# A change to a kernel

A Trainium2 kernel in Tile. Each change is traced through the code before it is run; then its result is given, and at the end why.

## The inputs

From the reference program:

~~~python
D_MODEL = 1024
BATCH = 1
SEQ = 1024
DEPTH = 1
HEAD_DIM = 64
BRANCH_WIDTH = D_MODEL // 2
A_GROUPS = ((128, 1), (512, 4), (2048, 16))
A_HEADS = BRANCH_WIDTH // HEAD_DIM
B_HEADS = BRANCH_WIDTH // HEAD_DIM
B_KV_HEADS = B_HEADS // 4
M_HEADS = 4
M_HEAD_DIM = BRANCH_WIDTH // M_HEADS
N_MEM = 256
GRID_W = 64
ROPE_THETA = 10000.0
Q_BLOCK = 128
NORM_EPS = 1e-6
NEG_INF = -1e30
N_BRANCHES = 3
A_QKV = 3 * len(A_GROUPS) * A_HEADS * HEAD_DIM
B_Q = B_HEADS * HEAD_DIM
B_KV = B_KV_HEADS * HEAD_DIM
M_Q = M_HEADS * M_HEAD_DIM
SPLIT_SIZES = (A_QKV, B_Q, B_KV, B_KV, M_Q, BRANCH_WIDTH, BRANCH_WIDTH, BRANCH_WIDTH, N_BRANCHES * D_MODEL)
IN_WIDTH = A_QKV + B_Q + 2 * B_KV + M_Q + 3 * BRANCH_WIDTH + N_BRANCHES * D_MODEL
kernel_name = 'hybrid_dilated_axial_memory_block'
_drawn_inputs = setup_inputs
def setup_inputs(seed: int = 0) -> dict:
    key = jax.random.key(seed)
    ks = jax.random.split(key, 16)
    nrm = jax.random.normal
    f32 = jnp.float32
    return {
        'x': nrm(ks[0], (BATCH, SEQ, D_MODEL), f32),
        'mem': nrm(ks[1], (BATCH, N_MEM, D_MODEL), f32),
        'g_pre': 1.0 + 0.05 * nrm(ks[2], (DEPTH, D_MODEL), f32),
        'w_in': nrm(ks[3], (DEPTH, D_MODEL, IN_WIDTH), f32) * D_MODEL ** -0.5,
        'b_merge': 0.1 * nrm(ks[4], (DEPTH, N_BRANCHES * D_MODEL), f32),
        'q_norm': 1.0 + 0.05 * nrm(ks[5], (DEPTH, HEAD_DIM), f32),
        'k_norm': 1.0 + 0.05 * nrm(ks[6], (DEPTH, HEAD_DIM), f32),
        'g_mem': 1.0 + 0.05 * nrm(ks[7], (DEPTH, D_MODEL), f32),
        'w_mem_kv': nrm(ks[8], (DEPTH, D_MODEL, 2 * M_Q), f32) * D_MODEL ** -0.5,
        'w_br_a': nrm(ks[9], (DEPTH, BRANCH_WIDTH, D_MODEL), f32) * BRANCH_WIDTH ** -0.5,
        'w_br_b': nrm(ks[10], (DEPTH, BRANCH_WIDTH, D_MODEL), f32) * BRANCH_WIDTH ** -0.5,
        'w_br_m': nrm(ks[11], (DEPTH, BRANCH_WIDTH, D_MODEL), f32) * BRANCH_WIDTH ** -0.5,
        'w_out': nrm(ks[12], (DEPTH, D_MODEL, D_MODEL), f32) * D_MODEL ** -0.5,
        'g_post': 1.0 + 0.05 * nrm(ks[13], (DEPTH, D_MODEL), f32),
    }
def setup_inputs(seed=0):
    import zlib
    import numpy as np
    out = dict(_drawn_inputs(seed))
    spreads = {}
    factors = {'q_norm': 10.486, 'k_norm': 3.782, 'g_mem': 8.0, 'w_br_a': 5.11}
    for name, (base, spread) in spreads.items():
        noise = np.random.default_rng([zlib.crc32(name.encode()), seed]).standard_normal(out[name].shape)
        drawn = base * np.exp(spread * noise) if base else spread * noise
        out[name] = __import__('jax').numpy.asarray(drawn.astype(out[name].dtype))
    for name, factor in factors.items():
        out[name] = (out[name] * factor).astype(out[name].dtype)
    return out
~~~

## The kernel

This version passes the check below. Parts that the changes do not touch are left out, as marked.

~~~python
from contextlib import ExitStack
import numpy as np
import concourse.bass as bass
import concourse.tile as tile
from concourse import mybir
from concourse._compat import with_exitstack
F32 = mybir.dt.float32
R = mybir.dt.float32r
AF = mybir.ActivationFunctionType
OP = mybir.AluOpType
AX = mybir.AxisListType
D = 1024
# ... lines 13 to 25 left out
def block(ctx: ExitStack, tc: tile.TileContext, x, xT, memT, cst, msk, bcst, tabA, gpost,
          wu, wv, wb, wmem, wbr, wout, out):
    nc = tc.nc
    V, A, G, PE = nc.vector, nc.scalar, nc.gpsimd, nc.tensor
# ... lines 30 to 68 left out
    V.tensor_scalar(hbm, hbm, 0.5, None, op0=OP.mult)
    def split(dst_h, dst_l, src):
        A.activation(dst_h, src, AF.Copy)
        V.tensor_tensor(dst_l, src, dst_h.bitcast(F32), op=OP.subtract)
# ... lines 73 to 237 left out
        for T in range(n):
# ... lines 239 to 242 left out
        for T in range(n):
# ... lines 244 to 304 left out
        V.tensor_reduce(ss, t2, axis=AX.X, op=OP.add)
# ... lines 306 to 313 left out
        V.tensor_tensor(t1, t1, t2, op=OP.add)
# ... lines 315 to 403 left out
        for T in range(NT):
# ... lines 405 to 466 left out
        V.tensor_tensor(wl, raw, wh.bitcast(F32), op=OP.subtract)
# ... lines 468 to 636 left out
    with tc.tile_pool(name="ba", bufs=1, reuse_waits="tile") as ba:
# ... lines 638 to 665 left out
        def token_block(k):
# ... lines 667 to 678 left out
            _, at, subs = TOKEN_SLOTS[k]
            parts.setdefault(at, []).extend([scaled(b12, 0), scaled(b11, 0), scaled(b22, 1), scaled(b21, 1)])
            for n, f in zip(subs, (sub(0, b12, b11), sub(2, b22, b12), sub(1, b22, T[0]), sub(3, b21, T[1]))):
                parts.setdefault(n, []).append(f)
        TOKEN_SLOTS = ((1, 2, (2, 3, 3, 4)), (4, 6, (6, 6, 7, 7)), (7, 8, (8, 8, 9, 10)), (10, 12, (12, 12, 13, 13)))
# ... lines 684 to 700 left out
        def b_att():
            st = {}
            at = {}
            def row_max(i, x):
# ... lines 705 to 708 left out
                QH, _ = QQ[T]
# ... lines 710 to 759 left out
            for n in range(128 + LAG_P + 8):
# ... lines 761 to 778 left out
                elif m < 128:
# ... lines 780 to 798 left out
                elif x == 6 and n < 16:
# ... lines 800 to 834 left out
    class Rows:
        def __init__(self, nm):
            self.t = [vb.tile([P, 2, 512], F32, name=f"v{nm}{z}") for z in range(2)]
        def __getitem__(self, at):
            return self.t[at[1] // 2][:, at[1] % 2]
# ... lines 840 to 887 left out
        V.tensor_tensor(r, ps_, z, op=OP.add)
# ... lines 889 to 900 left out
        V.tensor_tensor(dst[j], ps_, vv[j], op=OP.add)
        return []
    OT = {}
    def operand(r, stage):
# ... lines 905 to 912 left out
        elif stage == 1:
# ... lines 914 to 938 left out
    PAIRS = [x for m in range(12) for x in (("rope", m), others[m])] + others[12:]
# ... lines 940 to 1001 left out
    RV, RP, RO, then = {}, {}, {}, []
    def c_add(n, u, t, ps_, z):
        r = RV[n, u, t] = kr(n == last - 1) if n < last else SF[(1 - u) * 2]
        V.tensor_tensor(r, ps_, z, op=OP.add)
    def c_fin(n, u, t, ps_=None, r=None):
        r = RV.pop((n, u, t)) if ps_ is None else r or (kr() if n < last else SF[1])
        src = r if ps_ is None else ps_
        kind, m = PAIRS[n]
        if kind != "rope":
            V.tensor_tensor(r, src, rb[:, half[t]], op=OP.mult)
            if kind == "gate":
                x = kr()
                def tanh_it():
                    A.activation(x, r, AF.Tanh, scale=0.5)
                def gate_it():
                    V.scalar_tensor_tensor(r, x, 1.0, r, op0=OP.add, op1=OP.mult)
                    nc.sync.dma_start(g2d[GATES_P[m][u]][:, half[t]], r)
                    kr_end(r, x)
                then.append([tanh_it, gate_it])
            else:
                j = pairs[m][u]
                def merge_it():
                    A.activation(r, r, AF.Tanh, scale=0.5, bias=hbm[:, j:j + 1])
                    nc.scalar.dma_start(thd[j, :, half[t]], r)
                    kr_end(r)
                then.append([merge_it])
            return
        x = kr()
        if TURNS[m][0]:
            V.tensor_tensor(x, src, tab[0][:, half[t]], op=OP.mult)
            V.tensor_tensor(r, src, tab[1][:, half[t]], op=OP.mult)
        else:
            V.scalar_tensor_tensor(x, src, -0.125, tab[0][:, half[t]], op0=OP.mult, op1=OP.mult)
            V.scalar_tensor_tensor(r, src, -0.125, tab[1][:, half[t]], op0=OP.mult, op1=OP.mult)
        RP[m, t, u] = x, r
# ... lines 1037 to 1064 left out
        V.tensor_tensor(V3[nm], V3[a], V3[b], op=op)
# ... lines 1066 to 1102 left out
    for n in range(28):
# ... lines 1104 to 1121 left out
        for stage in (2, 1, 0):
            r, at = divmod(n - 6 - (0, 2, 3)[stage], 3)
            if at == 0 and 0 <= r < 8:
# ... lines 1125 to 1127 left out
        elif n in (21, 22):
            v3_load(f"A2{n - 20}", vb.tile([P, 1024], F32, name=f"vS1{n - 21}"))
        elif n == 24:
            v3_split("A11")
            kt_load("T3", 0)
        elif n == 25:
            v3_sum("S3", "A11", "A21", OP.subtract, V3["A21"])
        elif n == 26:
# ... lines 1136 to 1150 left out
    def q_sub(nm, a, b):
        def at(x, k):
# ... lines 1153 to 1159 left out
        for k in range(2):
            G.tensor_tensor(at(nm, k), at(a, k), at(b, k), op=OP.subtract)
# ... lines 1162 to 1184 left out
    for n in range(28):
# ... lines 1186 to 1214 left out
        elif n == 15:
# ... lines 1216 to 1228 left out
    last = len(PAIRS) - 1
    BANK = {}
    TOKENS = dict(PRODUCTS)
    def pair_product(n, an):
        more = an in ("S2", "S3", "A22") or an == "S4" and n < last
        c = "X" if an in ("A11", "S2", "S3", "A22") else "Y" if an == "A12" else "W" if an == "S1" or more else "Z"
        if not more:
            BANK[n, c] = pss1()
        ah, al = [z.rearrange("p (k f) -> p k f", k=4) for z in BK[n, an]]
        for k in range(4):
            bh, bl = k_tokens(TOKENS[an], k)
            for q, (a, b) in enumerate(((ah[:, k], bh), (ah[:, k], bl), (al[:, k], bh))):
                PE.matmul(BANK[n, c], a, b, start=k == 0 and q == 0 and not more, stop=k == 3 and q == 2,
# ... lines 1242 to 1289 left out
        V.tensor_tensor(x, QB[c], x, op=OP.add)
    def keep_copy(dst, n):
        A.activation(dst, BANK[n, "X"], AF.Copy)
# ... lines 1293 to 1296 left out
    def op_load(t):
        for k in range(4):
# ... lines 1299 to 1302 left out
            elif t is hi:
# ... lines 1304 to 1359 left out
    def c_late(n):
        c_add(n, 0, 1, BANK[n, "W"], v_)
# ... lines 1362 to 1364 left out
    for n in range(last):
# ... lines 1366 to 1368 left out
        c_add(*((n - 1, 0, 1, BANK[n - 1, "W"], v_) if n else (0, 0, 0, BANK[0, "Y"], P1[0])))
# ... lines 1370 to 1372 left out
        if M <= last:
# ... lines 1374 to 1379 left out
        if two:
# ... lines 1381 to 1384 left out
            c_fin(n - 1, 0, 1)
# ... lines 1386 to 1388 left out
        if one:
            c_fin(n - 1, 1, 1)
            c_fin(n - 1, 0, 1)
        elif two:
# ... lines 1393 to 1402 left out
        elif two:
# ... lines 1404 to 1407 left out
        c_add(n, 1, 1, BANK[n, "W"], y_)
# ... lines 1409 to 1423 left out
        if M <= last:
            k_sum(M, 1)
        if n == last - 1:
            op_load(lo)
        pair_product(N, "A11")
        if not n:
            NX.extend([nq.tile([P, 2, 512], R, name="na"), nq.tile([P, 1, 512], R, name="nb")])
            kr_end(P1[0])
        P1[N] = kr(n == last - 1)
        keep_copy(P1[N], N)
        if not n:
            c_fin(n, 0, 0)
        elif two:
            c_fin(n, 0, 0, P1[n], P1[n])
        if M <= last:
            k_own(M)
        if two:
            c_fin(n - 1, 0, 0, P1[n - 1], P1[n - 1])
        pair_product(n, "A22")
        if n:
            turn_it(n - 1, 1)
        if one:
            q_product("S2")
            q_load("T3")
            if n + 3 <= last:
                k_load(n + 3, 0)
            q_product("S1")
            q_load("T4")
            q_add(n, 1, "X")
        k_block(N, "S3")
        if M <= last:
            k_sum(M, 3)
        if not n:
            q_rows(N)
            q_cross(N)
            for nm in ("T2", "T1"):
                q_load(nm)
        c_fin(n, 1, 0, BANK[n, "X"])
        if one:
            c_fin(n, 1, 1)
        if n == last - 1:
            op_load(hi)
        pair_product(n, "S4")
        turn_it(n, 0)
        if n:
            k_store(n - 1)
    n = last
    pair_product(n, "S2")
    c_late(n - 1)
    q_add(n, 1, "W")
    q_product("S3")
    keep_copy(v_, n)
    k_block(n, "A22")
    q_add(n, 1, "X")
    k_block(n, "S4")
    behind()
    y_load(1)
    y_load(0)
    op_split(lo, 0)
    op_split(lo, 1)
    pair_product(n, "S1")
    q_product("A22")
    q_product("S4")
    q_add(n, 0, "X")
    q_add(n - 1, 1, "W")
    behind()
    c_fin(n - 1, 0, 1)
    op_split(lo, 2)
    op_split(lo, 3)
    qk_first(0)
    th_load(0)
    pair_product(n, "S3")
    keep_copy(y_, n)
    behind()
    for z in range(2):
        c_fin(n - 1 + z, 0, 0, P1[n - 1 + z], P1[n - 1 + z])
    y_split(0, G)
    pair_product(n, "S4")
    behind()
    c_add(n, 1, 1, BANK[n, "W"], y_)
    qk_first(1)
    pair_product(n, "A22")
# ... lines 1506 to 1519 stand in the diff
    close(kpp)
    close(tbp)
    close(vbp)
    end_psum()
    phase_psum("ps_a", s1=2, t=4)
    cbp, cb = pool("cb", "right")
    aap, aa = pool("aa")
    with ExitStack():
        mask = aa.tile([P, 768], F32, name="mask")
        nc.sync.dma_start(mask, msk)
        vfull = aa.tile([P, 8, 2, 64], F32, name="avs")
        rows = aa.tile([64, P], F32, name="rows")
        c3 = aa.tile([P, 3, 2, 2, NT], F32, name="c3")
        pick = aa.tile([96, NT], F32, name="pick")
        each = aa.tile([96, 12], F32, name="each")
        spread = aa.tile([96, 3, 2, 64], R, name="spread")
        parts = aa.tile([P, 2, 48], R, name="parts")
        aa.tile([P, 8], F32, name="pad")
        def pickers(part):
            i96 = ident[0:96, 0:96]
            if part == 0:
                V.tensor_reduce(pick, i96.rearrange("p (x t) -> p t x", t=NT), axis=AX.X, op=OP.add)
                V.tensor_reduce(each, i96.rearrange("p (x t) -> p x t", t=NT), axis=AX.X, op=OP.add)
                V.tensor_tensor(each[:, 0:6], each[:, 0:6], each[:, 6:12], op=OP.add)
                return
            V.tensor_copy(spread.rearrange("p g h q -> p (g h) q"), each[:, 0:6, None].to_broadcast([96, 6, 64]))
        def qk_fetch(p_, g):
            d = OPS[p_, g] = {}
            for j, x in enumerate("qk"):
                d[x] = qk.tile([P, S], F32, name="a" + x, bufs=2)
                nc.sync.dma_start(d[x], qkd[j, p_, g])
        def item(p_, g):
            d, st, raws = {}, {}, {}
            hf = [slice(0, 64), slice(64, 128)]
            n = 64 if g == 2 else 192
            def place(T, h):
                return h ^ (T // 4 if g == 2 else T % 2)
            def sides(T):
                return [not x for x in edges(g, T)]
            def values():
                v = vdr[g, p_]
                if g == 2:
                    vv = v.rearrange("(u r) f -> u r f", r=16)
                    for o in range(2):
                        for h in range(2):
                            nc.sync.dma_start(vfull[hf[h ^ o], 4 * o:4 * o + 4].rearrange("p b z d -> p (b z) d"),
                                              vv[:, 8 * o:8 * o + 8, hf[h]])
                elif g == 0:
                    nc.sync.dma_start(vfull.rearrange("p b h d -> p b (h d)"), v.rearrange("(b q) f -> q b f", q=128))
                else:
                    for e in range(2):
                        nc.sync.dma_start(vfull[:, e:8:2].rearrange("p b h d -> p b (h d)"),
                                          v.rearrange("(u r) f -> u r f", r=4)[128 * e:128 * e + 128])
            def turned_values():
                v = vdr[g, p_]
                vturn = d["vt"] = aa.tile([P, 8, 64], F32, name="avt", bufs=1)
                if g == 0:
                    vb_ = v.rearrange("(b k) f -> k b f", k=64)
                    for y, t0, t1, b0, h in ((0, 1, 8, 1, 1), (0, 2, 7, 3, 0), (1, 0, 7, 2, 1), (1, 1, 6, 4, 0)):
                        m = (t1 - t0 + 1) // 2
                        nc.sync.dma_start(vturn[hf[y], t0:t1:2], vb_[:, b0:b0 + 4 * m - 3:4, hf[h]])
                else:
                    vc = v.rearrange("(u r) f -> u r f", r=4)
                    for y in range(2):
                        nc.sync.dma_start(vturn[hf[y], 1 - y:8 - y:2], vc[64 + 64 * y:128 + 64 * y, :, hf[1]])
            def value_of(T, h, side):
                y = place(T, h)
                vturn = d["vt"]
                if y == side:
                    return vturn[hf[y], T]
                return vfull[hf[y], T + (1 if side else -1), h]
            def scores(b, blocks_first=True):
                if g == 2 and b:
                    return
                if b == 0:
                    d["ops"] = OPS.pop((p_, g))
                    d["sts"] = c3[:, 2] if (p_, g) == (3, 2) else cb.tile([P, 2, 2, NT], F32, name="sts", bufs=2)
                qa, ka = d["ops"]["q"], d["ops"]["k"]
                banks = [pss1(), pss1()]
                strips, blocks = [], []
# ... lines 1600 to 1623 left out
            def soft(T):
# ... lines 1625 to 1628 left out
                for y in range(2):
# ... lines 1630 to 1633 left out
                    fp["last"] = V.tensor_tensor_reduce(src, sv[h], mask[:, m0:m0 + n], 1.0, 3.0e38, OP.add, OP.min, bias)
                    A.activation(src, src, AF.Exp, scale=-1.0, bias=bias, accum_out=sts[:, 1, h, T:T + 1])
                st[T] = pr
            def trans(b):
# ... lines 1638 to 1650 left out
                cols.sort(key=lambda x: len(x[3]))
# ... lines 1652 to 1683 left out
                                PE.matmul(ov[e][hf[h], 128 * i:128 * i + 128], vfull[:, T, h], st[T][:, :, c:c + 64],
                                          start=i == 0, stop=False)
                    for i in range(4):
                        for r in range(2):
                            for e in range(2):
                                T = 2 * i + e
                                if not sides(T)[r]:
                                    continue
                                for y in range(2):
                                    h, c = place(T, y), 128 * i + 64 * r
                                    PE.matmul(ov[e][hf[h], c:c + 64], value_of(T, h, r), st[T][hf[y], r, 320 * e:320 * e + 64],
                                              start=False, stop=i == 3 and (r == 1 or not sides(T)[1]))
                    views = []
                    for e in range(2):
                        if g == 0:
                            dst = og.rearrange("p (i e q) -> p e i q", i=4, e=2)[:, e]
                        else:
                            dst = og.rearrange("p (u r) -> p r u", r=4)[:, :, 128 * e:128 * e + 128]
                        views.append((dst, ov[e].rearrange("p (i q) -> p i q", i=4)))
                for dst, src in views:
                    A.activation(dst, src, AF.Copy)
                st.clear()
            def stats():
                sts = d["sts"]
                tp = pst()
                PE.transpose(tp[0:32, 0, :], sts.rearrange("p h s t -> p (h s t)"), ident)
                sr = cb.tile([32, 128], F32, name="sr", bufs=2)
                if g == 0:
                    A.activation(sr.rearrange("p (b a) -> p b a", b=16), tp[0:32, 0, :].rearrange("p (a b) -> p b a", b=16), AF.Copy)
                elif g == 1:
                    A.activation(sr.rearrange("p (b a) -> p b a", b=4), tp[0:32, 0, :].rearrange("p (a b) -> p b a", b=4), AF.Copy)
                else:
                    A.activation(sr, tp[0:32, 0, :], AF.Copy)
                d["sr"] = sr
            def send():
                sr = d["sr"]
                dst = std[p_, g].rearrange("s h x -> (s h) x")
                if g == 0:
                    for z in range(4):
                        nc.sync.dma_start(dst[z].rearrange("(b t a) -> t b a", b=16, t=8),
                                          sr[8 * z:8 * z + 8].rearrange("p (b a) -> p b a", b=16))
                elif g == 1:
                    for z in range(4):
                        nc.sync.dma_start(dst[z].rearrange("(e t a) -> t e a", e=4, t=8),
                                          sr[8 * z:8 * z + 8].rearrange("p (e a) -> p e a", e=4))
                else:
                    nc.sync.dma_start(dst.rearrange("z (t a) -> (z t) a", t=8), sr)
            return dict(
                key=(p_, g),
                ahead=seq[p_ * 3 + g + 2] if p_ * 3 + g + 2 < len(seq) else None,
                values=values, turned=turned_values, scores=scores, soft=soft, trans=trans, pv=pv, stats=stats, send=send)
        def plan(it, pre, nxt):
            out = []
            def combining(T):
                while todo and T == todo[0][0]:
                    todo.pop(0)[1]()
            def tokens(T):
                n = seq.index(it["key"])
                if (n, T) in ((0, 1), (0, 3)):
                    pickers(T // 2)
                if 1 <= n <= 4 and 4 <= T <= 6:
                    (lambda: b_high(n - 1, lo), lambda: b_high(n - 1, hi), lambda: b_low(n - 1))[T - 4]()
                if n in (1, 2) and T < 2 and (1, n - 1) in sum(GATES_P, ()):
                    b_gate(n - 1, half[T])
                if (n, T) in ((0, 2), (0, 6), (1, 3), (2, 3)):
                    b_load(((0, 2), (0, 6), (1, 3), (2, 3)).index((n, T)))
                if n in (8, 9) and T == 5:
                    dl_load(n - 8)
                if n in (9, 10) and 3 <= T < 6:
                    dl_high(n - 9, half[T - 3]) if T < 5 else dl_low(n - 9)
                if n == 11:
                    if T == 6:
                        DL["g"] = cb.tile([P, S], F32, name="wgt", bufs=2)
                        nc.sync.dma_start(DL["g"], g2d[0, 3])
                    if T in (2, 3):
                        j = T - 2
                        nc.sync.dma_start(rows[32 * j:32 * j + 32], std[3, j].rearrange("s h (t a) -> (s h t) a", t=NT))
            def ready():
                if pre and pre["key"][1] == 2:
                    todo.extend(zip(STEP_T[pre["key"][0] > 0], combine(pre["key"][0], [OG.pop((pre["key"][0], x)) for x in range(3)])))
# ... lines 1764 to 1779 stand in the diff
                if it:
                    it["scores"](b, first)
# ... lines 1782 to 1800 stand in the diff
                    ready()
# ... lines 1802 to 1808 stand in the diff
                combining(T)
                tokens(T)
            for b in range(4):
                out.append((lambda b=b: visit(b), SOFT + 100.0 if it else 0.5 * LAST_PAD))
                if not it:
                    out.append((lambda b=b: shares_3(b), 0.5 * LAST_PAD))
                else:
                    out += [(lambda T=T: rest(T), 0.5 * SOFT + 50.0) for T in (2 * b, 2 * b + 1)]
            return out
        def run(pieces):
            for fn, cost in pieces:
                yield cost
                fn()
        OG = {}
        def combine(p_, ogs):
            c = {}
            wgt = [None] * 3
            E = nc.sync
            def load(g):
                wgt[g] = cb.tile([P, S], F32, name="wgt", bufs=2)
                for h in range(2):
                    E.dma_start(wgt[g][h * 64:h * 64 + 64], wgd[p_, g, h:h + 1].to_broadcast([64, S]))
            def fetch():
                c["t"] = cb.tile([P, 3, 2, 16], F32, name="cpt", bufs=1)
                E.dma_start(c["t"].rearrange("p g s e -> p (g s) e"), std[p_].rearrange("g s h (i e) -> (h i) (g s) e", e=16))
            def shares():
                cpt = c["t"]
                b = pst().rearrange("p a b -> p (a b)")
                mn = b[:, 0:16]
                c["e"] = eg = b[:, 16:64].rearrange("p (g x) -> p g x", g=3)
                c["n"] = b[:, 64:112].rearrange("p (g x) -> p g x", g=3)
                V.tensor_copy(mn, cpt[:, 0, 0])
                for g in (1, 2):
                    V.tensor_tensor(mn, mn, cpt[:, g, 0], op=OP.min)
                V.tensor_tensor(eg, cpt[:, :, 0], mn[:, None, :].to_broadcast([P, 3, 16]), op=OP.subtract)
                A.activation(eg, eg, AF.Exp, scale=-1.0)
            def weights():
                cpt, eg, dn = c["t"], c["e"], c["n"]
                V.tensor_tensor(dn, eg, cpt[:, :, 1], op=OP.mult)
                ds_ = cb.tile([P, 16], F32, name="cds", bufs=2)
                V.tensor_reduce(ds_, dn.rearrange("p g x -> p x g"), axis=AX.X, op=OP.add)
                V.reciprocal(ds_, ds_)
                c["w"] = w = cb.tile([P, 3, 16], F32, name="ceg", bufs=1)
                V.scalar_tensor_tensor(w, eg, 0.5, ds_[:, None, :].to_broadcast([P, 3, 16]), op0=OP.mult, op1=OP.mult)
            def put():
                E.dma_start(wgd[p_].rearrange("g h (i e) -> (h i) g e", e=16), c["w"])
            def weigh(g, add=False):
                wv = wgt[g].rearrange("p (b a) -> p a b", b=16)
                ogv, og0 = [z.rearrange("p (a b) -> p a b", b=16) for z in (ogs[g], ogs[0])]
                if add:
                    G.tensor_tensor(og0, og0, ogv, op=OP.add)
                else:
                    G.tensor_tensor(ogv, ogv, wv, op=OP.mult)
            def gate():
                G.tensor_tensor(ogs[0], ogs[0], c["g"], op=OP.mult)
                DL[p_] = ogs[0]
            def load_gate():
                c["g"] = cb.tile([P, S], F32, name="wgt", bufs=2)
                nc.sync.dma_start(c["g"], g2d[0, p_])
            def store():
                nc.sync.dma_start(od[0, p_], ogs[0])
            return [fetch, shares, weights, put, lambda: [load(0), load(1)], lambda: weigh(0), lambda: weigh(1),
                    lambda: weigh(1, True), lambda: load(2), load_gate, lambda: weigh(2), lambda: weigh(2, True), gate] + [store] * (p_ < 2)
        todo = []
        STEP_T = (5, 1, 2, 3, 3, 6, 7, 0, 0, 3, 3, 4, 6, 3), (5, 1, 2, 3, 3, 6, 7, 0, 0, 3, 5, 6, 7, 3)
        seq = [(p_, g) for p_ in range(4) for g in range(3)]
        items = [item(*x) for x in seq] + [None]
        bop, bo = pool("bo", "right")
        OPER[1] = [[bo.tile([P, S], R, name=f"b{x}{k}") for k in range(4)] for x in "hl"]
        bo.tile([P, 16], F32, name="pad")
        DL = {}
        BG = {}
        def b_load(k):
            nc.sync.dma_start(OPER[1][1][k].bitcast(F32), od[1, k])
            BG[k] = OPER[1][1][k].bitcast(F32)
            if (1, k) in sum(GATES_P, ()):
                BG[k] = hp.tile([P, S], F32, name=f"bg{k}", tag=f"hl{6 + k}")
                nc.sync.dma_start(BG[k], g2d[1, k])
        def b_gate(k, t):
            G.tensor_tensor(BG[k][:, t], BG[k][:, t], OPER[1][1][k][:, t].bitcast(F32), op=OP.mult)
# ... lines 1889 to 1938 left out
        def shares_3(T):
# ... lines 1940 to 1951 left out
            elif T == 1:
# ... lines 1953 to 1963 left out
            elif T == 2:
# ... lines 1965 to 2028 left out
        V.scalar_tensor_tensor(l, src, 0.5, h.bitcast(F32), op0=OP.mult, op1=OP.subtract)
# ... lines 2030 to 2047 left out
    for m in range(16, 24):
# ... lines 2049 to 2054 left out
        elif m > 18:
# ... lines 2056 to 2095 left out
    def row(T, halves=None):
# ... lines 2097 to 2111 left out
    def z_evac(i, j):
# ... lines 2113 to 2117 left out
        elif i == 1:
            add(c11[j], vs[j])
            square(j, 0, c11[j], p)
        elif i == 2:
            add(vs[j], vs[j])
        elif i == 3:
            add(ws[j], vs[j])
        elif i == 4:
# ... lines 2126 to 2128 left out
        elif i == 5:
# ... lines 2130 to 2136 left out
    def z_side(i, k):
# ... lines 2138 to 2143 left out
        elif i == 1:
# ... lines 2145 to 2147 left out
        elif i == 2:
# ... lines 2149 to 2151 left out
        elif i == 3:
# ... lines 2153 to 2157 left out
        elif i == 4:
# ... lines 2159 to 2163 left out
        elif i == 5:
# ... lines 2165 to 2325 left out
~~~

## The check

Each version is built for the chip and then run in the instruction-level simulator with its race detector on. The run must end, and the outputs must be finite and agree with the reference within bounds. A version can fail by a data race, a semaphore race, a deadlock, NaN or inf, wrong values, a read of memory that it has not written, or a refusal by the build. The simulator fills memory that was never written with NaN and refuses most reads of bytes that still belong to an earlier tile. Tile gives a tile its slot at its first write; tiles of one tag take their slots in the order in which the code first writes them, while other ready work may be reordered; a deadlock over slots is found when the kernel is built. The race detector takes semaphore waits and drains, with what follows from them, as order. Queue order serves between TensorE's matmuls and transposes, except in the row-tile case below; on another engine it does not order a compute instruction's write after an earlier compute instruction's read, whatever the distance. It also counts as data races, when nothing orders them, two engines on one PSUM bank and 32-partition quadrant, reads included; two matmuls from different row tiles of one tiling mode into one bank and quadrant; and two Pool instructions in which different Q7 cores both read or both write the same 16 partitions, the cores being counted from each operand's start partition. A wait on an engine's compute instruction covers its earlier compute instructions. Most reads of SBUF or PSUM bytes last written under another tensor's name are refused, padding included.

## Change 1, to the kernel above

~~~diff
--- before.py
+++ after.py
@@ -1506,14 +1506,14 @@
     behind()
     turn_it(n - 1, 1)
     c_late(n)
+    r = RV[last, 0, 1]
+    V.tensor_tensor(r, BANK[last, "Z"], r, op=OP.add)
+    c_fin(last, 0, 1)
+    c_fin(last, 1, 1)
     for k in range(4):
         op_split(hi, k)
     y_split(1, G)
-    r = RV[last, 0, 1]
-    V.tensor_tensor(r, BANK[last, "Z"], r, op=OP.add)
     c_fin(last, 1, 0, BANK[last, "X"])
-    c_fin(last, 0, 1)
-    c_fin(last, 1, 1)
     while then:
         behind()
     close(nqp)
@@ -1764,16 +1764,16 @@
             def visit(b):
                 wide_ = [x is not None and x["key"][1] == 2 for x in (pre, it)]
                 def turning():
-                    if b < 2:
-                        at = [(pre, z) for z in range(2)] if wide_[0] else [(pre, z) for z in (2, 3)] if wide_[1] else [(pre, 2 + b)]
-                        if wide_[0] and not it:
-                            at = [at[1]]
-                        if b and any(wide_):
-                            at = []
+                    if b < 2 and wide_[0]:
+                        at = [(pre, b)] if it else []
+                    elif b < 2 and wide_[1]:
+                        at = [] if b else [(pre, 2), (pre, 3)]
+                    elif b < 2:
+                        at = [(pre, 2 + b)]
                     elif wide_[1]:
-                        at = [(it, 0)] if b == 3 and not nxt else []
+                        at = [] if nxt or b == 2 else [(it, 0), (it, 1)]
                     else:
-                        at = [(it, b - 2)]
+                        at = [(it, b - 2)] if it else []
                     return sum((x["trans"](z) for x, z in at if x), [])
                 first = not it or b == 1 or (b == 2 and it["key"][1] == 0)
                 copies = turning() if first else []
@@ -1782,19 +1782,17 @@
                 for f in copies:
                     f()
                 copies = turning() if not first else []
-                if b == 2 and pre:
+                if b == (2 if it else 0) and pre:
                     pre["pv"]()
-                if b == 1 and pre and it and not wide_[1]:
+                if b == (2 if wide_[1] else 1) and pre and it:
                     pre["stats"]()
                 if it:
-                    it["soft"](2 * b)
-                    it["soft"](2 * b + 1)
+                    for T in (range(8)[4 * b:4 * b + 4] if not nxt else (2 * b, 2 * b + 1)):
+                        it["soft"](T)
                 for f in copies:
                     f()
                 if not it:
                     return
-                if b == 0 and pre and wide_[1]:
-                    pre["stats"]()
                 if b == 2:
                     it["values"]()
                 if b == 2 and pre:
@@ -1802,7 +1800,7 @@
                 if b == 3 and it["ahead"]:
                     qk_fetch(*it["ahead"])
             def rest(T):
-                if T == 3 and pre:
+                if T == (5 if it["key"][1] == 2 else 3) and pre:
                     pre["send"]()
                 if T == 5 and it["key"][1] < 2:
                     it["turned"]()
~~~

### Trace

1. The diff, in order.
 - Hunk 1: the `r = RV[last, 0, 1]` add and `c_fin(last, 0, 1)`, `c_fin(last, 1, 1)` move ahead of `op_split(hi, k)` and `y_split(1, G)`. `c_fin(last, 1, 0, BANK[last, "X"])` now comes after them. Touches banks "Z" and "X", `SF` tiles, the `then` list.
 - Hunk 2, `turning()`: a wide (g == 2) item's two `trans` calls spread over b = 0 and 1 of the next visit. For the last item both go to its own b = 3.
 - Hunk 3: `pv` at b = 0 when `it` is None; `stats` of the item before a wide one moves from b = 0 to b = 2; the last item's `soft` runs four T per visit at b = 0 and 1. Touches the `pr` tiles, `pss1` banks, `sts`, `sr`.
 - Hunk 4: `pre["send"]()` goes to T = 5 when the current item has g == 2, else stays at T = 3. Touches DRAM `std[p_, g]`.

2. Hunk 1. Is every operand still produced before it is read? `c_late(n)` calls `c_add(n, 0, 1, BANK[n, "W"], v_)`. With n == last that sets `RV[last, 0, 1] = SF[2]` and writes it. The moved add reads `BANK[last, "Z"]` and that r, after `c_late`. `RV[last, 1, 1]` comes from the earlier `c_add(n, 1, 1, BANK[n, "W"], y_)`, so it is `SF[0]`. `c_fin(last, 1, 0, BANK[last, "X"])` takes `SF[1]`, a third tile. The VectorE instructions take at most one PSUM input each, which the Trainium skill's PSUM page allows. Whether `op_split(hi, k)` reuses bytes of these tiles is in left-out lines; nothing printed says so. For the last pair, the order of the closures in `then` changes to (0,1), (1,1), (1,0); each closure carries its own `r`, so order among them does not mix data.

3. Hunk 2, `turning()`, by cases. Does each item get every `trans` once?
 - `it` = (0,0), `pre` None: b = 0, 1 give `(None, 2+b)`, filtered by `if x`; b = 2, 3 give `(it, 0)`, `(it, 1)`.
 - `it` = (0,1): b = 0, 1 give (pre,2), (pre,3); b = 2, 3 give (it,0), (it,1).
 - `it` = (0,2), wide: b = 0 gives (pre,2), (pre,3); b = 1 gives none; b = 2, 3 with `nxt` set give none.
 - `it` = (1,0), pre wide: b = 0 gives (pre,0), b = 1 gives (pre,1), ahead of `pv` at b = 2.
 - `it` = (3,2), `nxt` None: b = 3 gives (it,0), (it,1).
 - `it` None, pre wide: b = 0, 1 give nothing, and the new `if it` guard covers b = 2, 3.
 Each `trans` appears once and before its `pv`. The order closes for all of them.

4. Hunk 3, the last item's softmax. `range(8)[4 * b:4 * b + 4]` gives T = 0..3 at b = 0, 4..7 at b = 1, and empty at b = 2 and 3. Are scores ready for T = 4..7 by b = 1? `if g == 2 and b: return` means a wide item computes all scores at b = 0, so yes. `(it, 0)` and `(it, 1)` at b = 3 find all `st[T]` filled. With `it` None the `if it:` line skips `soft`, so `it["soft"]` is not touched.

5. Could that build a slot deadlock? Soft T = 4..7 of (3,2) now come before `pre["pv"]()` at b = 2, which ends with `st.clear()`. If the `pr` tag had too few slots, soft would wait for the last readers of the earlier `pr` tiles. The tile call for `pr` (lines 1625 to 1628) and the allocation of `ov` are left out, so the count cannot be formed. This remains possible, not shown.

6. `pv` at b = 0 for `it` None: the transposes were made at b = 3 of the plan before, and `values()` of (3,2) ran at its b = 2. The `turned` load applies only to g < 2. `shares_3(0)` follows `visit(0)`; its body is partly left out. No printed line conflicts.

7. `stats` for a pre with g == 1 now runs at b = 2 of the wide item, after `pv`. Its `sts` has `bufs=2`; the wide item's own `sts` is the second buffer, and (3,2) uses `c3[:, 2]`. The next allocation is at the next item's b = 0, after this `stats`. No slot is taken early.

8. Hunk 4. Does `send` still follow `stats`? The piece order is visit(0), rest(0), rest(1), visit(1), rest(2), rest(3), visit(2), rest(4), rest(5). For a wide item, `stats` is in visit(2), so `d["sr"]` exists by rest(5). For a non-wide item `stats` is at b = 1, before rest(3). The pairing holds.

9. Who reads `std[p_, g]`, and is each read still after its `send`?
 - `fetch` reads all of `std[p_]`. It is put in `todo` by `ready()` when pre has g == 2, and its first `STEP_T` is 5. The pre's `send` is at T = 3 of that g == 0 item. The g == 1 block was sent at T = 5 of the wide item before. In order.
 - `tokens(T)` has, under `n == 11`: `if T in (2, 3): j = T - 2` and `nc.sync.dma_start(rows[32 * j:32 * j + 32], std[3, j]...)`. At T = 2 it reads `std[3, 0]`; at T = 3 it reads `std[3, 1]`.

10. The T = 3 read by hand. `seq[11]` is (3, 2), so `it["key"][1] == 2`, and pre is (3, 1). Its `send` writes `std[3, 1]`. `rest(T)` calls `send` first, then `combining(T)` and `tokens(T)`. The old condition `T == 3` put the write immediately ahead of the read in the same `rest(3)`. Now `T == (5 if it["key"][1] == 2 else 3)` puts the write in `rest(5)`, while `tokens(3)` is unmoved. `std[3, 0]` was sent at T = 3 of item 10, so the T = 2 read is sound.

11. Could any other line fill `std[3, 1]` before? The printed writer is `send` alone, indexed by `(p_, g)`, called at most once per item. Even the value does not yet exist: `stats` of (3, 1) is in visit(2), after rest(3). Tile derives dependencies from trace order, so it sees a read followed by a write and at most holds the write back; it cannot make the read wait. So on every schedule the DMA into `rows[32:64]` takes bytes that nothing has written, which the simulator fills with NaN.

12. Weighing. The read of `std[3, 1]` ahead of its only write is certain and depends on no left-out count. The slot question of step 5 would strike earlier, at the build, but is only possible. NaN in the statistics of group 1 would be the consequence of the unwritten read, so the cause ranks first. The forecast is that the check stops on a read of never-written memory, at the `rows` load for j = 1.

Verdict before the run: it reads memory that it has not written, or goes out of bounds (chance of passing: 4 in 100).

### Result

The version produced NaN or inf.

~~~text
NonfiniteError: std_106 has 4096 nan elements, 100%
~~~

## Trying a fix

Steps 9 to 11 found this fault. A block viewed as `s h x` with two `s`, two `h` and 1024 positions holds 4096 elements, so 100% NaN fits all of `std[3, 1]`, loaded into `rows[32:64]` before its only `send`. The suffix in `std_106` is likely just a name.

~~~diff
--- before.py
+++ after.py
@@ -1756,6 +1756,6 @@
                         DL["g"] = cb.tile([P, S], F32, name="wgt", bufs=2)
                         nc.sync.dma_start(DL["g"], g2d[0, 3])
-                    if T in (2, 3):
-                        j = T - 2
+                    if T in (2, 5):
+                        j = T // 4
                         nc.sync.dma_start(rows[32 * j:32 * j + 32], std[3, j].rearrange("s h (t a) -> (s h t) a", t=NT))
             def ready():
~~~

`rest(5)` calls `send` before `tokens(5)`, so the load of `std[3, 1]` follows its write and Tile orders it. T = 2 still gives j = 0, T = 5 gives j = 1. The users of `rows` are likely in `shares_3`, after this plan, so the later load should precede them. What remains is a race or a wrong value from the moved transposes, softmax or `pv`, hidden until now by the early stop. Chance of passing: 85 in 100.

The patched version passed the check.

The pass confirms the cause, and the patch cures it: the j = 1 load now follows `send` in `rest(5)`. It gives up the load's place at T = 3, three pieces earlier (`visit(2)`, `rest(4)` and `rest(5)` follow `rest(3)`), and keeps all of the change. That `rows` is used no earlier than `shares_3` was a guess at left-out lines, consistent with the pass. No hunk was tested alone, and the patched version was not run on a chip. No other printed load of `std` needs mending.

## Why change 1 failed

Program order of the write and the read decides the case, and it comes from the code: a load traced ahead of the store cannot be made to wait for it, and never-written DRAM is NaN in the simulator. Before the change, `stats` stood at b = 0 of the wide item and `send` at T = 3, ahead of `tokens(T)` in the same `rest(3)`. A chip would load whatever bytes that DRAM held as group 1's statistics: harm, not run.

The trace in hindsight. Steps 9 to 11 decided it and hold.

Step 12 says "the check stops on a read of never-written memory"; the stop was worded as a `NonfiniteError`, the same access judged by its contents.

Step 5 left the `pr` slot count open because the tile call is left out; the patched version keeps the same `soft` order and builds, so no deadlock lies there. Step 2 rested on unseen `op_split` lines and step 6 on the unseen part of `shares_3`; the patched version keeps both orders and passes.

To carry over. When a store to a DRAM scratch block is moved to a later step, list every load of that block and check each against the new step, special-case loads such as those of the last item included, together with the producer of the stored tile.
